# Layer 1 decay matrices: full log-decay difference from one row-tiled F32R matmul per four heads, with its constants moved into the unused Q0 space

A Trainium2 kernel in Tile, reviewed for correctness before it was run.

## The reference

~~~python
import math
import jax, jax.numpy as jnp
from jax import lax
import numpy as np
D_MODEL = 1024
BATCH = 1
SEQ = 256
DEPTH = 2
GRID_W = 64
CTX_LEN = 256
N_MOD = 9
D_FF = 2816
CONV_CH = D_MODEL
CONV_K = 31
DN_DK = 128
DN_DV = 128
DN_HEADS = D_MODEL // 128
DN_HK = DN_HEADS * DN_DK
DN_HV = DN_HEADS * DN_DV
SHORT_K = 3
CHUNK = 64
EPS = 1e-6
O_CONV = 0
O_QKV = O_CONV + 2 * CONV_CH
O_Z = O_QKV + 2 * DN_HK + DN_HV
O_AB = O_Z + DN_HV
O_GATE = O_AB + 4 * DN_HEADS
N_IN = O_GATE + 2 * D_MODEL
kernel_name = "hybrid_conformer_gdn_prefix_dit"
def _rms(x, g):
    xf = x.astype(jnp.float32)
    y = xf * lax.rsqrt(jnp.mean(xf * xf, axis=-1, keepdims=True) + EPS)
    return y.astype(x.dtype) * g
def _layernorm(x, g, b):
    xf = x.astype(jnp.float32)
    mu = jnp.mean(xf, axis=-1, keepdims=True)
    var = jnp.mean(jnp.square(xf - mu), axis=-1, keepdims=True)
    return ((xf - mu) * lax.rsqrt(var + EPS)).astype(x.dtype) * g + b
def _l2norm(x):
    xf = x.astype(jnp.float32)
    return xf * lax.rsqrt(jnp.sum(xf * xf, axis=-1, keepdims=True) + EPS)
def _modulate(n, shift, scale):
    return n * (1.0 + scale) + shift
def _swiglu(x, w13, w2):
    a, b = jnp.split(x @ w13, 2, axis=-1)
    return (jax.nn.silu(a) * b) @ w2
def _dwconv(x, w):
    k = w.shape[0]
    return lax.conv_general_dilated(
        x, w[:, None, :].astype(x.dtype), window_strides=(1,), padding=[(k // 2, k // 2)],
        dimension_numbers=("NWC", "WIO", "NWC"), feature_group_count=x.shape[-1])
def _conformer_conv(u, rows, dw, dw_b, ln_g, ln_b, proj):
    a, gate = jnp.split(u, 2, axis=-1)
    y = a * jax.nn.sigmoid(gate)
    b, t, ch = y.shape
    y = _dwconv(y.reshape(b * rows, t // rows, ch), dw).reshape(b, t, ch) + dw_b
    y = jax.nn.silu(_layernorm(y, ln_g, ln_b))
    return y @ proj
def _dn_inputs(p_qkv, p_ab, short_w, a_log, dt_bias):
    b, t, _ = p_qkv.shape
    qkv = jax.nn.silu(_dwconv(p_qkv, short_w))
    q, k, v = jnp.split(qkv, [DN_HK, 2 * DN_HK], axis=-1)
    q = _l2norm(q.reshape(b, t, DN_HEADS, DN_DK)) * (DN_DK ** -0.5)
    k = _l2norm(k.reshape(b, t, DN_HEADS, DN_DK))
    v = v.reshape(b, t, DN_HEADS, DN_DV).astype(jnp.float32)
    ab = p_ab.astype(jnp.float32).reshape(b, t, 2, 2, DN_HEADS)
    g = -jnp.exp(a_log.astype(jnp.float32)) * jax.nn.softplus(ab[:, :, 0] + dt_bias.astype(jnp.float32))
    beta = jax.nn.sigmoid(ab[:, :, 1])
    return q, k, v, g, beta
def _chunk_gdr(q, k, v, g, beta, s0):
    b, t, h, dk = q.shape
    dv = v.shape[-1]
    n = t // CHUNK
    def blocks(a):
        return jnp.moveaxis(a.reshape(b, n, CHUNK, h, *a.shape[3:]), 2, 3)
    q, k, v, g, beta = (blocks(a) for a in (q, k, v, g, beta))
    g = jnp.cumsum(g, axis=-1)
    idx = jnp.arange(CHUNK)
    incl = idx[:, None] >= idx[None, :]
    strict = idx[:, None] > idx[None, :]
    decay = jnp.exp(jnp.where(incl, g[..., :, None] - g[..., None, :], -jnp.inf))
    kb = k * beta[..., None]
    a_mat = jnp.einsum("bnhid,bnhjd->bnhij", kb, k) * decay
    lower = jnp.where(strict, a_mat, 0.0) + jnp.eye(CHUNK, dtype=a_mat.dtype)
    rhs = jnp.concatenate([v * beta[..., None], kb * jnp.exp(g)[..., None]], axis=-1)
    sol = lax.linalg.triangular_solve(lower, rhs, left_side=True, lower=True, unit_diagonal=True)
    u, w = sol[..., :dv], sol[..., dv:]
    qk = jnp.einsum("bnhid,bnhjd->bnhij", q, k) * decay
    def step(s, blk):
        qb, kbk, ub, wb, gb, qkb = blk
        v_new = ub - jnp.einsum("bhck,bhkv->bhcv", wb, s)
        o = (jnp.einsum("bhck,bhkv->bhcv", qb * jnp.exp(gb)[..., None], s)
             + jnp.einsum("bhij,bhjv->bhiv", qkb, v_new))
        g_last = gb[..., -1:]
        s = (s * jnp.exp(g_last)[..., None]
             + jnp.einsum("bhck,bhcv->bhkv", kbk * jnp.exp(g_last - gb)[..., None], v_new))
        return s, o
    xs = tuple(jnp.moveaxis(a, 1, 0) for a in (q, k, u, w, g, qk))
    s_final, o = lax.scan(step, s0, xs)
    o = jnp.moveaxis(jnp.moveaxis(o, 0, 1), 2, 3).reshape(b, t, h, dv)
    return o, s_final
def _scan_dir(q, k, v, g, beta, s0, reverse):
    if reverse:
        q, k, v, g, beta = (jnp.flip(a, axis=1) for a in (q, k, v, g, beta))
    o, s = _chunk_gdr(q, k, v, g, beta, s0)
    return (jnp.flip(o, axis=1) if reverse else o), s
def _merge_out(p, o, rows, conv_dw, conv_dw_b, conv_ln_g, conv_ln_b, conv_proj, dn_onorm, dn_proj, w_out):
    b, t, _ = p.shape
    y_conv = _conformer_conv(p[..., O_CONV:O_QKV], rows, conv_dw, conv_dw_b, conv_ln_g, conv_ln_b, conv_proj)
    z = p[..., O_Z:O_AB].reshape(b, t, DN_HEADS, DN_DV)
    o = _rms(o.astype(p.dtype), dn_onorm) * jax.nn.silu(z)
    y_dn = o.reshape(b, t, DN_HV) @ dn_proj
    g_conv, g_dn = jnp.split(p[..., O_GATE:N_IN], 2, axis=-1)
    return (jax.nn.sigmoid(g_conv) * y_conv + jax.nn.sigmoid(g_dn) * y_dn) @ w_out
def _mixer(n_lat, n_ctx, rows, w_in, conv_dw, conv_dw_b, conv_ln_g, conv_ln_b, conv_proj,
           dn_short, dn_a_log, dn_dt_bias, dn_onorm, dn_proj, w_out, need_ctx_out):
    p_lat = n_lat @ w_in
    p_ctx = n_ctx @ w_in
    ql, kl, vl, gl, bl = _dn_inputs(p_lat[..., O_QKV:O_Z], p_lat[..., O_AB:O_GATE], dn_short, dn_a_log, dn_dt_bias)
    qc, kc, vc, gc, bc = _dn_inputs(p_ctx[..., O_QKV:O_Z], p_ctx[..., O_AB:O_GATE], dn_short, dn_a_log, dn_dt_bias)
    s0 = jnp.zeros((n_ctx.shape[0], DN_HEADS, DN_DK, DN_DV), jnp.float32)
    o_lat = 0.0
    o_ctx = 0.0
    for d, rev in enumerate((False, True)):
        oc, s_ctx = _scan_dir(qc, kc, vc, gc[:, :, d], bc[:, :, d], s0, rev)
        ol, _ = _scan_dir(ql, kl, vl, gl[:, :, d], bl[:, :, d], s_ctx, rev)
        o_lat = o_lat + ol
        o_ctx = o_ctx + oc
    y_lat = _merge_out(p_lat, o_lat, rows, conv_dw, conv_dw_b, conv_ln_g, conv_ln_b, conv_proj, dn_onorm, dn_proj, w_out)
    if not need_ctx_out:
        return y_lat, None
    y_ctx = _merge_out(p_ctx, o_ctx, 1, conv_dw, conv_dw_b, conv_ln_g, conv_ln_b, conv_proj, dn_onorm, dn_proj, w_out)
    return y_lat, y_ctx
def setup_inputs(seed: int = 0) -> dict:
    key = jax.random.key(seed)
    ks = jax.random.split(key, 32)
    def nrm(k, shape, scale=1.0):
        return scale * jax.random.normal(k, shape, jnp.float32)
    dt = jnp.exp(jax.random.uniform(ks[20], (DEPTH, 2, DN_HEADS), jnp.float32, math.log(1e-3), math.log(1e-1)))
    return {
        "x": nrm(ks[0], (BATCH, SEQ, D_MODEL)),
        "c": nrm(ks[1], (BATCH, D_MODEL)),
        "ctx": nrm(ks[2], (BATCH, CTX_LEN, D_MODEL)),
        "c_ctx": nrm(ks[3], (D_MODEL,)),
        "ada_w": nrm(ks[4], (DEPTH, D_MODEL, N_MOD * D_MODEL), 0.5 * D_MODEL ** -0.5),
        "ada_b": nrm(ks[5], (DEPTH, N_MOD * D_MODEL), 0.02),
        "ffn1_norm": 1.0 + nrm(ks[6], (DEPTH, D_MODEL), 0.1),
        "ffn1_w13": nrm(ks[7], (DEPTH, D_MODEL, 2 * D_FF), D_MODEL ** -0.5),
        "ffn1_w2": nrm(ks[8], (DEPTH, D_FF, D_MODEL), D_FF ** -0.5),
        "mix_norm": 1.0 + nrm(ks[9], (DEPTH, D_MODEL), 0.1),
        "w_in": nrm(ks[10], (DEPTH, D_MODEL, N_IN), D_MODEL ** -0.5),
        "conv_dw": nrm(ks[11], (DEPTH, CONV_K, CONV_CH), CONV_K ** -0.5),
        "conv_dw_b": nrm(ks[12], (DEPTH, CONV_CH), 0.02),
        "conv_ln_g": 1.0 + nrm(ks[13], (DEPTH, CONV_CH), 0.1),
        "conv_ln_b": nrm(ks[14], (DEPTH, CONV_CH), 0.02),
        "conv_proj": nrm(ks[15], (DEPTH, CONV_CH, D_MODEL), CONV_CH ** -0.5),
        "dn_short": nrm(ks[16], (DEPTH, SHORT_K, 2 * DN_HK + DN_HV), SHORT_K ** -0.5),
        "dn_a_log": jnp.log(jax.random.uniform(ks[17], (DEPTH, 2, DN_HEADS), jnp.float32, 1.0, 16.0)),
        "dn_dt_bias": dt + jnp.log(-jnp.expm1(-dt)),
        "dn_onorm": 1.0 + nrm(ks[18], (DEPTH, DN_DV), 0.1),
        "dn_proj": nrm(ks[19], (DEPTH, DN_HV, D_MODEL), DN_HV ** -0.5),
        "w_out": nrm(ks[21], (DEPTH, D_MODEL, D_MODEL), D_MODEL ** -0.5),
        "ffn2_norm": 1.0 + nrm(ks[22], (DEPTH, D_MODEL), 0.1),
        "ffn2_w13": nrm(ks[23], (DEPTH, D_MODEL, 2 * D_FF), D_MODEL ** -0.5),
        "ffn2_w2": nrm(ks[24], (DEPTH, D_FF, D_MODEL), D_FF ** -0.5),
        "final_norm": 1.0 + nrm(ks[25], (D_MODEL,), 0.1),
    }
def reference(x, c, ctx, c_ctx, ada_w, ada_b, ffn1_norm, ffn1_w13, ffn1_w2, mix_norm, w_in,
              conv_dw, conv_dw_b, conv_ln_g, conv_ln_b, conv_proj, dn_short, dn_a_log, dn_dt_bias,
              dn_onorm, dn_proj, w_out, ffn2_norm, ffn2_w13, ffn2_w2, final_norm):
    rows = x.shape[1] // GRID_W
    h = x
    hc = ctx
    for l in range(DEPTH):
        last = l == DEPTH - 1
        ml = jnp.split((jax.nn.silu(c) @ ada_w[l] + ada_b[l])[:, None, :], N_MOD, axis=-1)
        mc = jnp.split(jax.nn.silu(c_ctx) @ ada_w[l] + ada_b[l], N_MOD, axis=-1)
        h = h + 0.5 * ml[2] * _swiglu(_modulate(_rms(h, ffn1_norm[l]), ml[0], ml[1]), ffn1_w13[l], ffn1_w2[l])
        hc = hc + 0.5 * mc[2] * _swiglu(_modulate(_rms(hc, ffn1_norm[l]), mc[0], mc[1]), ffn1_w13[l], ffn1_w2[l])
        y_lat, y_ctx = _mixer(
            _modulate(_rms(h, mix_norm[l]), ml[3], ml[4]), _modulate(_rms(hc, mix_norm[l]), mc[3], mc[4]), rows,
            w_in[l], conv_dw[l], conv_dw_b[l], conv_ln_g[l], conv_ln_b[l], conv_proj[l],
            dn_short[l], dn_a_log[l], dn_dt_bias[l], dn_onorm[l], dn_proj[l], w_out[l], not last)
        h = h + ml[5] * y_lat
        h = h + 0.5 * ml[8] * _swiglu(_modulate(_rms(h, ffn2_norm[l]), ml[6], ml[7]), ffn2_w13[l], ffn2_w2[l])
        if not last:
            hc = hc + mc[5] * y_ctx
            hc = hc + 0.5 * mc[8] * _swiglu(_modulate(_rms(hc, ffn2_norm[l]), mc[6], mc[7]), ffn2_w13[l], ffn2_w2[l])
    return _rms(h, final_norm)
_drawn_inputs = setup_inputs
def setup_inputs(seed=0):
    import zlib
    import numpy as np
    out = dict(_drawn_inputs(seed))
    spreads = {}
    factors = {'ctx': 3.493,
     'c_ctx': 5.927,
     'conv_dw_b': 8.0,
     'conv_ln_g': 3.167,
     'conv_ln_b': 8.0,
     'dn_onorm': 3.675,
     'ffn2_norm': 2.708}
    for name, (base, spread) in spreads.items():
        noise = np.random.default_rng([zlib.crc32(name.encode()), seed]).standard_normal(out[name].shape)
        drawn = base * np.exp(spread * noise) if base else spread * noise
        out[name] = __import__('jax').numpy.asarray(drawn.astype(out[name].dtype))
    for name, factor in factors.items():
        out[name] = (out[name] * factor).astype(out[name].dtype)
    return out
~~~

## The kernel before

This version passed the check below.

Parts that the change does not touch are left out, as marked.

~~~python
from contextlib import ExitStack
from itertools import chain
from types import SimpleNamespace
import numpy as np
import concourse.bacc as _bacc
import concourse.bass as bass
from concourse import bass_utils, mybir
from concourse.masks import make_identity, make_lower_triangular, make_upper_triangular
from concourse.tile import TileContext
F32 = mybir.dt.float32
F32R = mybir.dt.float32r
AF = mybir.ActivationFunctionType
ALU = mybir.AluOpType
AX = mybir.AxisListType
PSUM = bass.MemoryType.PSUM
DRAM = bass.MemoryType.DRAM
D, KT, DFF, FT, H = 1024, 8, 2816, 22, 8
T = 512
EPS = 1e-6
FULL = slice(0, T)
STREAM = (slice(0, 256), slice(256, 512))
PLAN = ((0, 2, 3, 4, 4, 5, 6, 7, 9, 11, 15, 15, 16, 16), (6, 7, 8, 9, 10, 11, 12, 13, 14, 15, 15, 16, 17, 18))
MERGE = ((19, 1), (24, 1))
CP = (1000, 0)
HOMES = (0, 0, 0, 0, 288, 288)
PAD = [128, 72]
def blk(b):
    return slice(32 * b, 32 * b + 32)
class Rows(list):
    def __getitem__(self, i):
        return list.__getitem__(self, i[1])[i[0], i[2]] if isinstance(i, tuple) else list.__getitem__(self, i)
class Net:
    def __init__(self, ctx, tc, a, out):
        self.tc, self.nc, self.a, self.out = tc, tc.nc, a, out
        nc = tc.nc
        pool = lambda name, bufs, **kw: ctx.enter_context(tc.tile_pool(name=name, bufs=bufs, **kw))
# ... lines 37 to 50 left out
        cst = lambda name, n=128: self.cp.tile([128, n], F32, name=name)
# ... lines 52 to 66 left out
    def left(self, name, bufs=1):
        return self.tc.tile_pool(name=name, bufs=bufs, side="left", reuse_waits="tile")
    def right(self, name, bufs=1):
        return self.tc.tile_pool(name=name, bufs=bufs, side="right", reuse_waits="tile")
    def psm(self):
        return self.pm.tile([128, 512], F32, tag="pm", name="pm")
    def psx(self):
        return self.px.tile([128, 512], F32, tag="px", name="px")
    def w512(self, name):
        return self.wk.tile([128, 512], F32, tag="w512", name=name, bufs=4)
# ... lines 77 to 81 left out
    def beside(self, jobs, calls):
        self.bg, self.rate, self.credit = jobs, len(jobs) / calls, 0.0
    def split(self, hi, lo, x):
        nc = self.nc
        nc.scalar.activation(out=hi, in_=x, func=AF.Copy)
        nc.vector.tensor_tensor(out=lo, in0=x, in1=hi.bitcast(F32), op=ALU.subtract)
    def weights(self, src, nk, pool=None, parts=None):
        nc = self.nc
        if parts:
            out = tuple(self.wp.tile([128, 8, 128], F32R, tag=t, name=t) for t in ("whi", "wlo"))
# ... lines 92 to 95 left out
        raw = self.rawp.tile([128, 8, 128], F32, tag="raw", name="raw")
        nc.sync.dma_start(out=raw[:, :nk, :], in_=src.rearrange("(k p) m -> p k m", p=128))
        kw = dict(bufs=4) if pool else {}
        hi, lo = ((pool or self.wp).tile([128, 8, 128], F32R, tag=t, name=t, **kw) for t in ("whi", "wlo"))
# ... lines 100 to 103 left out
    def halve(self, src, key):
        nc = self.nc
        self.parts[key] = parts = [self.dp.tile([128, 1024], F32, name=f"{n}_{key[0]}_{key[1]}") for n in ("hi", "lo")]
        def job():
            raw = self.rawp.tile([128, 8, 128], F32, tag="raw", name="raw")
            nc.sync.dma_start(out=raw, in_=src.rearrange("(k p) m -> p k m", p=128))
            hi, lo = (self.wp.tile([128, 8, 128], F32R, tag=t, name=t) for t in ("whi", "wlo"))
# ... lines 111 to 116 left out
        return [job, store]
    def column(self, src, col, parts=None):
        nk, k0, out = src.shape[0] // 128, 0, []
        if parts:
# ... lines 121 to 124 left out
        return out
    def mm3(self, ps, w, x, tok, n=None):
        nc = self.nc
        n = n or w[-1][1] + w[-1][2]
        for (wh, wl), k0, g in w:
            for j in range(g):
                k = k0 + j
                for p, (u, v) in enumerate(((wh, x[0]), (wh, x[1]), (wl, x[0]))):
                    nc.tensor.matmul(ps, lhsT=u[:, j, :], rhs=v[:, k, tok], start=k == 0 and p == 0, stop=k == n - 1 and p == 2)
    def project(self, src, col, x, tok, parts=None):
        ps = self.psm()
        w = self.column(src, col, parts)
        self.mm3(ps[:, tok], w, x, tok)
        return ps
    def project_halves(self, specs, x, after=None):
        ps = [self.psm() for _ in specs]
        ws = [self.column(src, col) for src, col in specs]
# ... lines 142 to 147 left out
    def rows_to_cols(self, pieces, name, bufs=None):
# ... lines 149 to 158 left out
        cols = self.vp.tile([128, tot], F32, tag=name, name=name, **({} if bufs is None else dict(bufs=bufs))) if bufs != 0 else self.w512(name)[:, :tot]
        nc.vector.tensor_copy(out=cols, in_=ps[:, :tot])
        return cols
    def start(self, pool):
        nc, a = self.nc, self.a
        self.h = self.hp.tile([128, KT, T], F32, tag="h", name="h")
        xs, ss = [], self.sp.tile([128, 4], F32, tag="ss", name="ss", bufs=1)
        for t in range(4):
            src = (a["ctx"], a["x"])[t // 2][0]
            x = pool.tile([128, 1024], F32, tag="tok", name="xtok")
            nc.scalar.dma_start(out=x, in_=src[(t % 2) * 128:(t % 2) * 128 + 128, :])
            xs.append(x)
        self.decay, self.dtb = (self.cp.tile([128, 2, 2, 8], F32, name=n) for n in ("decay", "dtb"))
# ... lines 172 to 178 left out
        self.sc = self.cp.tile([128, 8, 32], F32, name="sc")
# ... lines 180 to 182 left out
        for t, x in enumerate(xs):
            junk = pool.tile([128, 1024], F32, tag="junk", name="junk", bufs=1)
# ... lines 185 to 193 left out
    def layer(self, l):
# ... lines 195 to 200 left out
        y.mods = vp.tile([128, 9, 8, 2], F32, tag="mods", name="mods")
        y.nA = vp.tile([128, 3, 8, 2], F32, tag="nA", name="nA")
        y.gate = vp.tile([128, 3, 8, 2], F32, tag="gate", name="gate")
        return y
    def mixer_vectors(self, y):
# ... lines 206 to 208 left out
        y.cdw = vp.tile([128, 31, 8], F32, tag="cdw", name="cdw", bufs=1)
# ... lines 210 to 236 left out
    def ada_now(self, y, part, pool):
# ... lines 238 to 240 left out
        for k in (0, 4):
            for m in range(2):
                c0 = m * 1024 + part * 256
                wt = pool.tile([128, 4, 256], F32, tag="adaw", name="adaw", bufs=10)
# ... lines 245 to 251 left out
    def ada(self, y, mods):
        nc = self.nc
        w = self.a["ada_w"][y.l]
        def job(m, r, k, st):
            wt = self.rawp.tile([128, 2, 512], F32, tag="raw", name="adaw")
            c0 = m * 1024 + r * 512
            nc.sync.dma_start(out=wt, in_=w[k * 128:(k + 2) * 128, c0:c0 + 512].rearrange("(k p) c -> p k c", p=128))
            if k == 0:
                st.acc = self.bgp.tile([128, 2, 512], F32, tag="aacc", name="aacc", bufs=2)
# ... lines 261 to 279 left out
    def sums(self):
        self.all = self.wk.tile([128, 512], F32, tag="acc", name="acc", bufs=1)
        self.acc = [self.all[:, st] for st in STREAM]
    def sq_add(self, m, s):
# ... lines 284 to 287 left out
        t = self.wk.tile([128, 256], F32, tag="sq", name="sq", bufs=2)
        nc.scalar.activation(out=t, in_=self.h[:, m, STREAM[s]], func=AF.Square)
        nc.vector.tensor_tensor(out=self.acc[s], in0=self.acc[s], in1=t, op=ALU.add)
    def token_rstd(self, acc, count, ps=None):
        nc = self.nc
        nt = acc.shape[-1] // 128
# ... lines 294 to 297 left out
    def token_pow(self, ss, count):
        nc = self.nc
        nt = ss.shape[-1]
        ms = self.sp.tile([128, 4], F32, tag="ms", name="ms")
        nc.vector.tensor_scalar(out=ms[:, :nt], in0=ss, scalar1=1.0 / count, scalar2=EPS, op0=ALU.mult, op1=ALU.add)
        rs = self.sp.tile([128, 4], F32, tag="rs", name="rs")
# ... lines 304 to 313 left out
    def open_norm(self):
        self.np_ctx = ExitStack()
        pool = self.np_ctx.enter_context(self.right("np"))
        self.n = (pool.tile([128, KT, T], F32R, name="nh"), pool.tile([128, KT, T], F32R, name="nl"))
        pool.tile([128, ((288 - next(self.homes) - 32) % 512 + 32) // 4], F32, name="home")
    def norm(self, y, q, s, bc=None, ks=range(KT)):
        nc = self.nc
        nh, nl = self.n
        st = STREAM[s]
        bc = bc if bc is not None else self.rstd(self.acc[s], D)[:, :256]
        for k in ks:
            t1 = self.wk.tile([128, 256], F32, tag="t1", name="t1", bufs=3)
            nc.vector.scalar_tensor_tensor(out=t1, in0=self.h[:, k, st], scalar=y.nA[:, q, k, s:s + 1], in1=bc,
                                           op0=ALU.mult, op1=ALU.mult)
            B = y.mods[:, 3 * q, k, s:s + 1]
            nc.scalar.activation(out=nh[:, k, st], in_=t1, func=AF.Identity, bias=B)
            nc.vector.scalar_tensor_tensor(out=nl[:, k, st], in0=t1, scalar=B, in1=nh[:, k, st].bitcast(F32),
                                           op0=ALU.add, op1=ALU.subtract)
    def update_h(self, y, q, ps, m, s):
        st = STREAM[s]
# ... lines 334 to 358 left out
    def ffn(self, y, q, streams, nxt, jobs, ahead=()):
# ... lines 360 to 365 left out
        with self.left("gp") as gp, self.left("bgp") as self.bgp:
            if len(streams) == 1:
                gp.tile(PAD, F32, name="home")
            gh = gp.tile([128, FT, T], F32R, name="gh")
            gl = gp.tile([128, FT, T], F32R, name="gl")
# ... lines 371 to 373 left out
            for f in range(FT):
                pa = ahead.pop(0) if ahead else self.project(w13, f * 128, x, tok)
                pb = ahead.pop(0) if ahead else self.project(w13, DFF + f * 128, x, tok)
                t = self.w512("silu")[:, tok]
                nc.scalar.activation(out=t, in_=pa[:, tok], func=AF.Silu)
                nc.vector.tensor_tensor(out=t, in0=t, in1=pb[:, tok], op=ALU.mult)
                self.split(gh[:, f, tok], gl[:, f, tok], t)
            xctx.close()
            self.residual(y, q, w2, (gh, gl), streams, nxt, 1)
    def short_conv(self, y, ps, m, tok, outs):
        nc = self.nc
        w = [y.dns[:, j * 24 + m:j * 24 + m + 1] for j in range(3)]
        t = self.w512("sconv")
        d3 = t[:, tok].rearrange("p (s t) -> p s t", t=256)
        x = ps[:, tok].rearrange("p (s t) -> p s t", t=256)
# ... lines 389 to 394 left out
    def cols(self, name):
        return self.sp.tile([128, 2, 4, 8], F32, tag="tk_" + name, name=name, bufs=1)
    def decays(self, y, ps):
        nc, sp = self.nc, self.sp
        flat = lambda x: x.rearrange("p d t h -> p (d t h)")
        ab = self.w512("ab")
        nc.vector.tensor_copy(out=ab[:32, :], in_=ps[:32, :])
        pt = self.psx()
        for t in range(4):
            nc.tensor.transpose(pt[:, t * 32:(t + 1) * 32], ab[:32, t * 128:(t + 1) * 128], self.ident[:32, :32])
        pv = pt[:, :128].rearrange("p (t x d h) -> p x d t h", t=4, x=2, d=2)
        x, g, e = self.cols("x"), self.cols("g"), self.cols("e")
        y.beta = self.cols("beta")
        nc.vector.tensor_tensor(out=x, in0=pv[:, 0], in1=self.dtb[:, y.l].unsqueeze(2).to_broadcast([128, 2, 4, 8]), op=ALU.add)
        for d in range(2):
            nc.scalar.activation(out=y.beta[:, d], in_=pv[:, 1, d], func=AF.Tanh, scale=0.5)
        nc.vector.tensor_scalar(out=flat(y.beta), in0=flat(y.beta), scalar1=0.5, scalar2=0.5, op0=ALU.mult, op1=ALU.add)
        nc.vector.scalar_tensor_tensor(out=flat(e), in0=flat(x), scalar=-1.0, in1=flat(x), op0=ALU.mult, op1=ALU.min)
        nc.scalar.activation(out=flat(e), in_=flat(e), func=AF.Exp)
        nc.scalar.activation(out=flat(e), in_=flat(e), func=AF.Ln, bias=self.ones[:, 0:1])
        nc.vector.scalar_tensor_tensor(out=flat(x), in0=flat(x), scalar=0.0, in1=flat(e), op0=ALU.max, op1=ALU.add)
        nc.vector.tensor_tensor(out=g, in0=x, in1=self.decay[:, y.l].unsqueeze(2).to_broadcast([128, 2, 4, 8]), op=ALU.mult)
        yield
        pg = self.psx()
        for d in range(2):
            nc.tensor.matmul(pg[:, d * 32:(d + 1) * 32], lhsT=self.tri[d], rhs=flat(g)[:, d * 32:(d + 1) * 32], start=True, stop=True)
        nc.tensor.matmul(pg[:, 64:128], lhsT=self.ones, rhs=flat(g), start=True, stop=True)
        y.gc = gc = x
        gl, y.egc, y.egl, y.kd = e, self.cols("egc"), self.cols("egl"), self.cols("kd")
        nc.vector.tensor_copy(out=flat(gc), in_=pg[:, :64])
        nc.vector.tensor_copy(out=flat(gl), in_=pg[:, 64:128])
        nc.scalar.activation(out=flat(y.egc), in_=flat(gc), func=AF.Exp)
        nc.scalar.activation(out=flat(y.egl), in_=flat(gl), func=AF.Exp)
        nc.vector.tensor_tensor(out=flat(gl), in0=flat(gl), in1=flat(gc), op=ALU.subtract)
        nc.scalar.activation(out=flat(y.kd), in_=flat(gl), func=AF.Exp)
        yield
        ps = self.psx()
        if y.l == 0:
            nc.tensor.transpose(ps[:64, :128], flat(gc), self.ident)
            sb = self.w512("gr")[:64, :128]
            nc.vector.tensor_copy(out=sb, in_=ps[:64, :128])
            y.rows = self.dp.tile([64, 128], F32, name=f"grow{y.l}")
            nc.sync.dma_start(out=y.rows, in_=sb)
        else:
            both = self.w512("gr")[:, :128]
            self.split(both[:, :64].bitcast(F32R), both[:, 64:], flat(gc))
            nc.tensor.transpose(ps[:, :128], both, self.ident)
            nc.vector.tensor_tensor(out=y.rows, in0=y.heads.unsqueeze(2).to_broadcast([128, 8, 128]),
                                    in1=ps[:, :128].unsqueeze(1).to_broadcast([128, 8, 128]), op=ALU.mult)
        y.ngc = self.cols("r")
        nc.vector.tensor_scalar(out=flat(y.ngc), in0=flat(gc), scalar1=-1.0, scalar2=None, op0=ALU.mult)
    def decay_matrices(self, y, R):
        nc = self.nc
        for s in range(2 if y.l == 0 else 0):
            for d in range(2):
                r0 = d * 32 + s * 16
                nc.gpsimd.dma_start(out=R[s][:, d].rearrange("p t h i -> p (t h i)"),
                                    in_=y.rows[r0:r0 + 16, :].rearrange("a b -> (a b)").partition_broadcast(128))
        for s in range(2):
            for d in range(2):
                for tt in range(2):
                    t = 2 * s + tt
                    e = R[s][:, d, tt]
                    if y.l == 0:
                        nc.vector.tensor_tensor(out=e, in0=e, in1=self.cap[d].unsqueeze(1).to_broadcast([128, 8, 128]), op=ALU.add)
                    for hs in (slice(0, 4), slice(4, 8)) if y.l else ():
                        ps = self.psx()
                        nc.tensor.matmul(ps, lhsT=y.pick[:, d * 4 + t, :], rhs=y.rows[:, hs].rearrange("p h i -> p (h i)"), start=True, stop=True)
                        nc.vector.tensor_tensor(out=e[:, hs], in0=ps.rearrange("p (h i) -> p h i", h=4),
                                                in1=self.cap[d].unsqueeze(1).to_broadcast([128, 4, 128]), op=ALU.add)
                    for h in range(8):
                        nc.scalar.activation(out=e[:, h], in_=e[:, h], func=AF.Exp, bias=y.ngc[:, d, t, h:h + 1])
                    yield
    def inverse_norms(self, y, ss):
        nc, sp = self.nc, self.sp
        both = y.l == 0
        sb = self.w512("ssb")
        if both:
            nc.vector.tensor_copy(out=sb, in_=ss)
        else:
            nc.vector.tensor_copy(out=sb[:64, :256], in_=ss[:64, :256])
            nc.vector.tensor_copy(out=sb[:, 256:], in_=ss[:, 256:])
        pt = self.psx()
        r, u = self.cols("r"), self.cols("g")
        y.rk, y.rq = r[:, 0], r[:, 1]
        for t in range(4):
            np_ = 128 if both or t >= 2 else 64
            nc.tensor.transpose(pt[:, t * 128:t * 128 + np_], sb[:np_, t * 128:(t + 1) * 128], self.ident[:np_, :np_])
        pv = pt.rearrange("p (t x q r) -> p x t q r", t=4, x=2, q=2)
        if not both:
            nc.vector.memset(u[:, 1, 0:2], 1.0)
        for x_, (s1, s2) in enumerate(((1.0, EPS), (128.0, 128.0 * EPS))):
            t0 = 0 if both or x_ == 0 else 2
            for q in range(2):
                nc.vector.tensor_scalar(out=u[:, x_, t0:, q * 4:q * 4 + 4], in0=pv[:, x_, t0:, q, 0:4],
                                        scalar1=s1, scalar2=s2, op0=ALU.mult, op1=ALU.add)
        flat = lambda x: x.rearrange("p d t h -> p (d t h)")
        w = self.cols("e")
        r, u, w = flat(r), flat(u), flat(w)
        nc.scalar.activation(out=w, in_=u, func=AF.Ln)
        nc.scalar.activation(out=r, in_=w, func=AF.Exp, scale=-0.5)
        nc.vector.tensor_tensor(out=w, in0=r, in1=r, op=ALU.mult)
        nc.vector.scalar_tensor_tensor(out=w, in0=w, scalar=-0.5, in1=u, op0=ALU.mult, op1=ALU.mult)
        nc.vector.scalar_tensor_tensor(out=r, in0=w, scalar=1.5, in1=r, op0=ALU.add, op1=ALU.mult)
        rkb = y.rk.unsqueeze(1).to_broadcast([128, 2, 4, 8])
        y.nb, y.ns = self.cols("nb"), self.cols("ns")
        two = lambda x: x.rearrange("p d t h -> p d (t h)")
        nc.vector.tensor_tensor(out=y.beta, in0=y.beta, in1=rkb, op=ALU.mult)
        nc.vector.scalar_tensor_tensor(out=two(y.nb), in0=two(y.beta), scalar=-1.0, in1=two(rkb), op0=ALU.mult, op1=ALU.mult)
        nc.vector.tensor_tensor(out=y.ns, in0=y.nb, in1=y.egc, op=ALU.mult)
    def gram(self, y, R, K, Q, pool, psp):
        nc = self.nc
        for t in range(4):
# ... lines 508 to 510 left out
            if need_q:
                pt = pool.tile([128, 2, 8, 128], F32, tag="m8", name="pt")
            for h2 in range(4):
                ps = self.psx()
                for j in range(2):
                    h = h2 * 2 + j
                    nc.tensor.matmul(ps[:, j * 128:(j + 1) * 128], lhsT=K[s][:, h, tok], rhs=K[s][:, h, tok], start=True, stop=True)
                    if need_q:
                        nc.tensor.matmul(ps[:, 256 + j * 128:256 + (j + 1) * 128], lhsT=K[s][:, h, tok], rhs=Q[s][:, h, tok], start=True, stop=True)
                hs = slice(h2 * 2, h2 * 2 + 2)
                e = R[s][:, :, tt, hs, :]
                for x in ((1, 0) if need_q else (0,)):
                    src = ps[:, x * 256:x * 256 + 256].rearrange("p (h i) -> p h i", h=2).unsqueeze(1).to_broadcast([128, 2, 2, 128])
                    nc.vector.tensor_tensor(out=pt[:, :, hs, :] if x else e, in0=src, in1=e, op=ALU.mult)
            if need_q:
                nc.sync.dma_start(out=psp[t], in_=pt.rearrange("p d h i -> p (d h i)"))
    def solve(self, y, R, pool, beside):
        nc = self.nc
        dv = nc.vector
        m8 = lambda name: pool.tile([128, 2, 32, 32], F32, tag="m8", name=name)
        nbu = self.sp.tile([128, 2, 32], F32, tag="nbu", name="nbu", bufs=1)
        dv.transpose(out=nbu.rearrange("p d i -> p (d i)"), in_=y.nb.rearrange("p d t h -> p (d t h)"))
        G = m8("G")
        for s in range(2):
            for b in range(4):
                for d in range(2):
                    nc.scalar.activation(out=G[blk(b), d, s * 16:(s + 1) * 16, :],
                                         in_=R[s][blk(b), d, :, :, blk(b)].rearrange("p t h i -> p (t h) i"), func=AF.Copy)
                if b % 2:
                    beside()
        M = m8("M")
        dv.transpose(out=M[:, 0], in_=G[:, 0].rearrange("p u i -> p i u"))
        dv.transpose(out=M[:, 1].rearrange("p a b -> p b a"), in_=G[:, 1].rearrange("p u i -> p i u"))
        dv.tensor_tensor(out=M[:, 0], in0=M[:, 0], in1=nbu[:, 0].unsqueeze(2).to_broadcast([128, 32, 32]), op=ALU.mult)
        dv.tensor_tensor(out=M[:, 1], in0=M[:, 1], in1=nbu[:, 1].unsqueeze(1).to_broadcast([128, 32, 32]), op=ALU.mult)
        X = m8("X")
        nc.gpsimd.memset(X, 0.0)
        dv.memset(X.rearrange("p d a b -> p d (a b)")[:, :, 0:1024:33], 1.0)
        for k in range(31):
            r, c = 31 - k, k + 1
            tmp = [pool.tile([128, 256], F32, tag=f"tmp{d}", name="tmp", bufs=1)[:, :r * c].rearrange("p (r c) -> p r c", r=r)
                   for d in range(2)]
            for d in range(2):
                dv.tensor_tensor(out=tmp[d], in0=M[:, d, k + 1:, k:k + 1].to_broadcast([128, r, c]),
                                 in1=X[:, d, k:k + 1, 0:c].to_broadcast([128, r, c]), op=ALU.mult)
            for d in range(2):
                dv.tensor_tensor(out=X[:, d, k + 1:, 0:c], in0=X[:, d, k + 1:, 0:c], in1=tmp[d], op=ALU.add)
        XT = m8("XT")
# ... lines 559 to 561 left out
    def merge_blocks(self, y, R, X, XT, pool, xpool, beside):
        nc = self.nc
        dv = nc.vector
        XN = xpool.tile([128, 32, 64], F32, name="XN")
        XB = xpool.tile([128, 2, 32, 32], F32, name="XB")
        nc.gpsimd.memset(XN[blk(0), :, 32:], 0.0)
        nc.gpsimd.memset(XN[blk(3), :, :32], 0.0)
        for d in range(2):
            dv.transpose(out=XB[:, d].rearrange("p u j -> p j u"), in_=X[:, d].rearrange("p a b -> p b a") if d == 0 else X[:, d])
        j0 = (0, 32, 0, 32)
        for d, bs in ((0, (0, 1)), (1, (2, 3))):
            for b in bs:
                nc.scalar.activation(out=XN[blk(b), :, j0[b]:j0[b] + 32], in_=XB[blk(b), d], func=AF.Copy)
        Y = pool.tile([128, 32, 64], F32, tag="m8", name="Y")
        nbf = y.nb.rearrange("p d t h -> p (d t h)")
        bm = self.sp.tile([128, 2, 32], F32, tag="bm", name="bm", bufs=1)
        for d in range(2):
            for b in range(4):
                if b % 2 != d:
                    nc.gpsimd.tensor_copy(out=bm[blk(b), 0], in_=nbf[blk(b), d * 32:(d + 1) * 32])
            hs = slice(64, 128) if d == 0 else slice(0, 64)
            nc.gpsimd.tensor_copy(out=bm[hs, 1], in_=nbf[hs, d * 32:(d + 1) * 32])
        at = lambda d, u: (R[u // 16], d, (u % 16) // 8, u % 8)
        def Rb(d, u, p, c):
# ... lines 586 to 588 left out
        for g in range(2):
            py = self.psx()
            for v in range(16):
                u = g * 16 + v
# ... lines 593 to 623 left out
        for g in range(4):
            py = self.psx()
            for v in range(8):
                u = g * 8 + v
                for d in range(2):
                    F, S = half[d], half[1 - d]
# ... lines 630 to 635 left out
        for g in range(4):
            px = self.psx()
            for v in range(8):
                u = g * 8 + v
                for d in range(2):
                    F, S = half[d], half[1 - d]
# ... lines 642 to 644 left out
            for d in range(2):
                F, S = half[d], half[1 - d]
                nc.scalar.activation(out=R[g // 2][F, d, g % 2, :, S], in_=px[F, :].rearrange("p (v j) -> p v j", j=64), func=AF.Copy)
    def scan(self, y, S, R, K, qsp, V, o, psp, pool, beside):
        nc = self.nc
        tile = lambda name, bufs: pool.tile([128, 4, 128], F32, tag=name, name=name, bufs=bufs)
# ... lines 651 to 708 left out
        def update(g):
# ... lines 710 to 713 left out
            if g.need_o:
# ... lines 715 to 717 left out
                if g.first:
                    nc.scalar.activation(out=o[:, g.t, g.hs, :], in_=four(po), func=AF.Copy)
                else:
                    nc.vector.tensor_tensor(out=o[:, g.t, g.hs, :], in0=four(po), in1=o[:, g.t, g.hs, :], op=ALU.add)
            if g.first:
                nc.scalar.activation(out=S[g.d][:, g.hs, :], in_=four(p), func=AF.Copy)
            elif not g.last:
                for j in range(4):
# ... lines 726 to 735 left out
    def conv(self, y, glu, ysp, ysum, pool, tok):
        nc = self.nc
        ctx = tok.start == 0
        for k in range(KT):
            x = pool.tile([128, 8, 94], F32, tag="cx", name="cx")
# ... lines 741 to 752 left out
            o = pool.tile([128, 512], F32, tag="cy", name="cy")
# ... lines 754 to 765 left out
    def conv_norm(self, y, ysp, ysum, tok, tile, yh, yl):
        nc = self.nc
        pm = self.psx()
        nc.tensor.matmul(pm[:, tok], lhsT=self.ones, rhs=ysum[:, tok], start=True, stop=True)
        mean = tile("h", 6, "mean", F32)[:, tok]
        nc.vector.tensor_scalar(out=mean, in0=pm[:, tok], scalar1=1.0 / D, scalar2=None, op0=ALU.mult)
        acc, ts = ysum[:, tok], []
        for k in range(KT):
# ... lines 774 to 777 left out
            nc.sync.dma_start(out=t, in_=ysp[k][:, tok])
            nc.vector.tensor_tensor(out=t, in0=t, in1=mean, op=ALU.subtract)
            if k == 0:
                nc.scalar.activation(out=acc, in_=t, func=AF.Square)
            else:
                q = self.w512("ysq")[:, tok]
                nc.scalar.activation(out=q, in_=t, func=AF.Square)
                nc.vector.tensor_tensor(out=acc, in0=acc, in1=q, op=ALU.add)
# ... lines 786 to 789 left out
        for k in range(KT):
            if k % 4 == 0:
                yield
            t = self.w512("yn")[:, tok]
            nc.vector.scalar_tensor_tensor(out=t, in0=ts[k], scalar=y.lng[:, k:k + 1], in1=r, op0=ALU.mult, op1=ALU.mult)
            nc.scalar.activation(out=t, in_=t, func=AF.Silu, bias=y.lnb[:, k:k + 1])
            yh.append(tile("h", k, "yh", F32R))
            yl.append(tile("l", k, "yl", F32R))
            self.split(yh[k][:, tok], yl[k][:, tok], t)
        yield
    def out_norm(self, y, o, s, zsp, oh, ol):
        nc = self.nc
        st, ts = STREAM[s], slice(2 * s, 2 * s + 2)
        so = self.sp.tile([128, 2, 8], F32, tag="so", name="so")
        for q in range(2):
            hs = slice(4 * q, 4 * q + 4)
            for tt in range(2):
                for h in range(4 * q, 4 * q + 4):
                    sq = self.wk.tile([128, 256], F32, tag="sq", name="osq", bufs=2)[:, :128]
                    nc.scalar.activation(out=sq, in_=o[:, 2 * s + tt, h, :], func=AF.Square, accum_out=so[:, tt, h:h + 1])
            sv, rq = so[:, :, hs], y.rq[:, ts, hs]
            nc.vector.tensor_tensor(out=sv, in0=sv, in1=rq, op=ALU.mult)
            nc.vector.scalar_tensor_tensor(out=sv, in0=sv, scalar=1.0 / 128, in1=rq, op0=ALU.mult, op1=ALU.mult)
            nc.vector.tensor_scalar(out=sv, in0=sv, scalar1=EPS, scalar2=None, op0=ALU.add)
            nc.gpsimd.tensor_tensor(out=sv, in0=sv, in1=self.mhalf[:, :8].rearrange("p (t h) -> p t h", t=2), op=ALU.pow)
            nc.vector.tensor_tensor(out=sv, in0=sv, in1=rq, op=ALU.mult)
            nc.vector.tensor_tensor(out=o[:, ts, hs, :], in0=o[:, ts, hs, :], in1=sv.unsqueeze(3).to_broadcast([128, 2, 4, 128]), op=ALU.mult)
            for h in range(4 * q, 4 * q + 4):
                z = self.wk.tile([128, 256], F32, tag="t1", name="z", bufs=3)
                nc.sync.dma_start(out=z, in_=zsp[h][:, st])
                ps = self.psx()
                for tt in range(2):
                    nc.tensor.transpose(ps[:, tt * 128:(tt + 1) * 128], o[:, 2 * s + tt, h, :], self.ident)
                nc.vector.scalar_tensor_tensor(out=z, in0=ps[:, :256], scalar=y.onorm, in1=z, op0=ALU.mult, op1=ALU.mult)
                self.split(oh[:, h, st], ol[:, h, st], z)
    def mixer(self, y, nxt):
        nc, a, l = self.nc, self.a, y.l
        w_in = a["w_in"][l]
        streams = (0, 1) if l == 0 else (1,)
        tok = FULL if l == 0 else STREAM[1]
        dram = lambda name, cols: self.dp.tile([128, cols], F32, name=f"{name}_{l}")
        hsp = dram("hsp", KT * T)
        psp = [dram(f"psp{t}", 2048) for t in range(4)]
        qsp = [dram(f"q{s}", 2048) for s in range(2)]
        zsp, asp, bsp, glu, ysp, msp = ([dram(f"{nm}{k}", T) for k in range(8)] for nm in ("z", "ga", "gb", "glu", "y", "m"))
        x, xctx = self.n, self.np_ctx
        stacks = {n: ExitStack() for n in ("conv", "k", "m8", "q", "xn", "o", "post", "scan", "oh", "m", "pad")}
        opn = lambda n, side, bufs=1: stacks[n].enter_context(side(n, bufs))
        kp = opn("k", self.left)
        R = [kp.tile([128, 2, 2, 8, 128], F32, name=f"R{s}") for s in range(2)]
        K = [kp.tile([128, 8, 256], F32, name=f"K{s}") for s in range(2)]
        m8 = opn("m8", self.left, 2)
        qp = opn("q", self.left)
        Q = [qp.tile([128, 8, 256], F32, name=f"Q{s}") for s in range(2)]
        cpool = opn("conv", self.right, 2)
        ahead = self.project_halves([(w_in, 6144), (w_in, 1024), (w_in, 0)], x)
        if l == 1:
            pair = m8.tile([128, 2, 8, 128], F32R, tag="m8", name="rows")
            y.rows, y.pick = pair[:, 0], pair[:, 1]
            y.heads, which = (self.sp.tile([128, 8], F32, tag=nm, name=nm, bufs=1) for nm in ("heads", "which"))
            nc.vector.tensor_reduce(out=y.heads, in_=self.ident.rearrange("p (x h) -> p h x", h=8), axis=AX.X, op=ALU.add)
            nc.vector.tensor_reduce(out=which, in_=self.ident.rearrange("p (x u h) -> p u x h", u=8, h=8), axis=AX.XY, op=ALU.add)
            nc.vector.tensor_copy(out=y.pick, in_=which.unsqueeze(2).to_broadcast([128, 8, 128]))
        steps = chain(self.decays(y, ahead.pop(0)), self.decay_matrices(y, R))
        for k in range(KT):
            next(steps)
            pg = ahead.pop(0) if ahead else self.project(w_in, 1024 + k * 128, x, tok)
            pa = ahead.pop(0) if ahead else self.project(w_in, k * 128, x, tok)
            t_ = self.w512("glu")
            nc.scalar.activation(out=t_[:, tok], in_=pg[:, tok], func=AF.Tanh, scale=0.5)
            nc.vector.scalar_tensor_tensor(out=t_[:, tok], in0=t_[:, tok], scalar=1.0, in1=pa[:, tok], op0=ALU.add, op1=ALU.mult)
            nc.sync.dma_start(out=glu[k][:, tok], in_=t_[:, tok])
        nc.sync.dma_start(out=hsp, in_=self.h.rearrange("p k t -> p (k t)"))
        ss = self.psx()
        def sums(r, sq4, sqs):
            for g, tk in enumerate(sqs):
                nc.tensor.matmul(ss[32 * g:32 * g + 32, tk], lhsT=self.sel[:, 31 - r:63 - r], rhs=sq4[:, g, tk],
                                 start=r == 0, stop=r == 3, tile_position=(0, 32 * g))
        wait = []
        for r in range(4):
            sq4 = m8.tile([128, 4, 512], F32, tag="m8", name="sq4")
            sqs = []
            for kq, h in ((0, r), (0, r + 4), (1, r), (1, r + 4)):
                next(steps, None)
                tk = tok if kq else FULL
                ps = self.project(w_in, (3072, 2048)[kq] + h * 128, x, tk)
                outs = [((K, Q)[kq][s][:, h, :], STREAM[s]) for s in (streams if kq else (0, 1))]
# ... lines 877 to 883 left out
        def gate(dst, col, fn, sc, k):
            ps = self.project(w_in, col + k * 128, x, tok, self.parts.get((l, col + k * 128)))
            t_ = self.w512("gz")
            nc.scalar.activation(out=t_[:, tok], in_=ps[:, tok], func=fn, scale=sc)
            nc.scalar.dma_start(out=dst[k][:, tok], in_=t_[:, tok])
        def value(h):
            ps = self.project(w_in, 4096 + h * 128, x, FULL, self.parts.get((l, 4096 + h * 128)))
            late.append((h, self.short_conv(y, ps, 16 + h, FULL, None)))
            if len(late) > 2:
                v_tokens(*late.pop(0))
        def v_tokens(h, vt):
            pt = self.psx()
            for t in range(4):
                nc.tensor.transpose(pt[:, t * 128:(t + 1) * 128], vt[:, t * 128:(t + 1) * 128], self.ident)
            if h == 0:
                V.append(self.hp.tile([128, 4, 1024], F32, tag="h", name="V"))
# ... lines 900 to 910 left out
        for s in streams:
            nc.sync.dma_start(out=qsp[s], in_=Q[s].rearrange("p h t -> p (h t)"))
        self.gram(y, R, K, Q, m8, psp)
        stacks["q"].close()
        X, XT = self.solve(y, R, m8, lambda: some(1))
        before, every = MERGE[l]
        some(before - 6)
        points = iter(range(12))
        self.merge_blocks(y, R, X, XT, m8, opn("xn", self.left), lambda: some(next(points) % every == 0))
        some(len(todo))
        for args in late:
            v_tokens(*args)
        ysum = self.wk.tile([128, 512], F32, tag="acc", name="ysum", bufs=1)
# ... lines 924 to 927 left out
        stacks["xn"].close()
        stacks["m8"].close()
        o = opn("o", self.right).tile([128, 4, 8, 128], F32, name="o")
        if l == 0:
            opn("pad", self.right).tile(PAD, F32, name="home")
        post = opn("post", self.right)
        ytile = lambda part, k, name, dt: post.tile([128, T], dt, tag=f"{part}{k}", name=name)
        yh, yl = Rows(), Rows()
        spool = opn("scan", self.right)
        S = [spool.tile([128, 8, 128], F32, name=f"S{d}") for d in range(2)]
        def load(src, name):
            t_ = self.w512(name)
            nc.sync.dma_start(out=t_[:, tok], in_=src[:, tok])
            return t_[:, tok]
        oh, ol, mh, ml = [None] * 4
        def branch(m, gate, w, parts, last):
            g, other = load(gate[m], "g"), load(msp[m], "other") if last else None
            ps = self.project(w[l], m * 128, parts, tok)
            nc.vector.scalar_tensor_tensor(out=g, in0=g, scalar=1.0, in1=ps[:, tok], op0=ALU.add, op1=ALU.mult)
            if last:
                nc.vector.tensor_tensor(out=g, in0=g, in1=other, op=ALU.add)
                self.split(mh[:, m, tok], ml[:, m, tok], g)
            else:
                nc.sync.dma_start(out=msp[m][:, tok], in_=g)
        norm = self.conv_norm(y, ysp, ysum, tok, ytile, yh, yl)
        step = lambda: next(norm)
        conv = [lambda m=m: branch(m, asp, a["conv_proj"], (yh, yl), False) for m in range(KT)]
        dn = [lambda m=m: branch(m, bsp, a["dn_proj"], (oh, ol), True) for m in range(KT)]
        beside = {}
        for i, f in zip(PLAN[l], [step] * 6 + conv):
# ... lines 958 to 961 left out
        self.h = self.hp.tile([128, KT, T], F32, tag="h", name="h")
        nc.sync.dma_start(out=self.h.rearrange("p k t -> p (k t)"), in_=hsp)
        op, mpool = opn("oh", self.left), opn("m", self.left)
        if l == 1:
            op.tile(PAD, F32, name="home")
        oh, ol = (op.tile([128, KT, T], F32R, name=nm) for nm in ("oh", "ol"))
        mh, ml = (mpool.tile([128, KT, T], F32R, name=nm) for nm in ("mh", "ml"))
# ... lines 969 to 979 left out
    def out_tile(self, m):
# ... lines 981 to 983 left out
        o = self.wk.tile([128, 256], F32, tag="t1", name="fin", bufs=3)
# ... lines 985 to 1040 left out
ORDER = ("x", "c", "ctx", "c_ctx", "ada_w", "ada_b", "ffn1_norm", "ffn1_w13", "ffn1_w2", "mix_norm", "w_in", "conv_dw",
         "conv_dw_b", "conv_ln_g", "conv_ln_b", "conv_proj", "dn_short", "dn_a_log", "dn_dt_bias", "dn_onorm", "dn_proj",
         "w_out", "ffn2_norm", "ffn2_w13", "ffn2_w2", "final_norm")
def kernel(**inputs):
    arrays = {n: np.ascontiguousarray(np.asarray(inputs[n])) for n in ORDER}
    nc = _bacc.Bacc("TRN2", target_bir_lowering=False, num_devices=1)
    aps = {n: nc.dram_tensor(n + "_in", v.shape, mybir.dt.from_np(v.dtype), kind="ExternalInput").ap()
           for n, v in arrays.items()}
    out = nc.dram_tensor("out_0_dram", arrays["x"].shape, F32, kind="ExternalOutput").ap()
# ... lines 1050 to 1055 left out
~~~

## The change

In layer 1 the pairwise difference gc_i − gc_j is to come straight out of the tensor engine. Each token tile gets a 32-row contraction: half the rows carry ones against gc_i, the other half carry −gc_j against ones, each as a hi/lo F32R split and masked by head. The bias then disappears, so one Exp over all eight heads replaces eight small activations. The small operands live in the space that layer 1's unused Q0 tile held, so the layout of the left stack stays the same.

~~~diff
--- before.py
+++ after.py
@@ -435,13 +435,25 @@
             nc.vector.tensor_copy(out=sb, in_=ps[:64, :128])
             y.rows = self.dp.tile([64, 128], F32, name=f"grow{y.l}")
             nc.sync.dma_start(out=y.rows, in_=sb)
         else:
-            both = self.w512("gr")[:, :128]
-            self.split(both[:, :64].bitcast(F32R), both[:, 64:], flat(gc))
-            nc.tensor.transpose(ps[:, :128], both, self.ident)
-            nc.vector.tensor_tensor(out=y.rows, in0=y.heads.unsqueeze(2).to_broadcast([128, 8, 128]),
-                                    in1=ps[:, :128].unsqueeze(1).to_broadcast([128, 8, 128]), op=ALU.mult)
+            hi, lo = self.cols("r"), y.lo
+            self.split(hi.bitcast(F32R), lo, gc)
+            for d in range(2):
+                cat = self.w512("gr")[:, :128]
+                cv = cat.rearrange("p (t x z h) -> p t x z h", t=4, x=2, z=2)
+                for z, v in enumerate((hi, lo)):
+                    nc.vector.tensor_copy(out=cv[:, :, :, z, :], in_=v[:, d].unsqueeze(2).to_broadcast([128, 4, 2, 8]))
+                if d:
+                    ps = self.psx()
+                nc.tensor.transpose(ps[:, :128], cat, self.ident)
+                nc.vector.tensor_scalar(out=y.left[:, d], in0=ps[:, :128], scalar1=y.isj, scalar2=y.isi, op0=ALU.mult, op1=ALU.add)
+                w = self.w512("gw")[:, :128]
+                nc.vector.tensor_scalar(out=w, in0=ps[:, :128], scalar1=y.isi, scalar2=y.isj, op0=ALU.mult, op1=ALU.subtract)
+                nc.vector.tensor_tensor(out=y.right[:, d], in0=y.heads.unsqueeze(2).to_broadcast([128, 8, 128]),
+                                        in1=w.unsqueeze(1).to_broadcast([128, 8, 128]), op=ALU.mult)
+        if y.l:
+            return
         y.ngc = self.cols("r")
         nc.vector.tensor_scalar(out=flat(y.ngc), in0=flat(gc), scalar1=-1.0, scalar2=None, op0=ALU.mult)
     def decay_matrices(self, y, R):
         nc = self.nc
@@ -458,12 +470,15 @@
                     if y.l == 0:
                         nc.vector.tensor_tensor(out=e, in0=e, in1=self.cap[d].unsqueeze(1).to_broadcast([128, 8, 128]), op=ALU.add)
                     for hs in (slice(0, 4), slice(4, 8)) if y.l else ():
                         ps = self.psx()
-                        nc.tensor.matmul(ps, lhsT=y.pick[:, d * 4 + t, :], rhs=y.rows[:, hs].rearrange("p h i -> p (h i)"), start=True, stop=True)
+                        nc.tensor.matmul(ps, lhsT=y.left[blk(t), d, :], rhs=y.right[blk(t), d, hs].rearrange("p h i -> p (h i)"),
+                                         start=True, stop=True, tile_position=(32 * t, 0))
                         nc.vector.tensor_tensor(out=e[:, hs], in0=ps.rearrange("p (h i) -> p h i", h=4),
                                                 in1=self.cap[d].unsqueeze(1).to_broadcast([128, 4, 128]), op=ALU.add)
-                    for h in range(8):
+                    if y.l:
+                        nc.scalar.activation(out=e, in_=e, func=AF.Exp)
+                    for h in range(0 if y.l else 8):
                         nc.scalar.activation(out=e[:, h], in_=e[:, h], func=AF.Exp, bias=y.ngc[:, d, t, h:h + 1])
                     yield
     def inverse_norms(self, y, ss):
         nc, sp = self.nc, self.sp
@@ -839,18 +854,21 @@
         R = [kp.tile([128, 2, 2, 8, 128], F32, name=f"R{s}") for s in range(2)]
         K = [kp.tile([128, 8, 256], F32, name=f"K{s}") for s in range(2)]
         m8 = opn("m8", self.left, 2)
         qp = opn("q", self.left)
-        Q = [qp.tile([128, 8, 256], F32, name=f"Q{s}") for s in range(2)]
+        if l == 1:
+            y.left, spare = qp.tile([128, 2, 128], F32R, name="left"), qp.tile([128, 7, 256], F32, name="spare")
+        Q = [None if l > s else qp.tile([128, 8, 256], F32, name=f"Q{s}") for s in range(2)]
         cpool = opn("conv", self.right, 2)
         ahead = self.project_halves([(w_in, 6144), (w_in, 1024), (w_in, 0)], x)
         if l == 1:
-            pair = m8.tile([128, 2, 8, 128], F32R, tag="m8", name="rows")
-            y.rows, y.pick = pair[:, 0], pair[:, 1]
-            y.heads, which = (self.sp.tile([128, 8], F32, tag=nm, name=nm, bufs=1) for nm in ("heads", "which"))
+            y.right = m8.tile([128, 2, 8, 128], F32R, tag="m8", name="right")
+            spare = spare[:, 0]
+            y.heads, both, y.lo = spare[:, :8], spare[:, 8:10], spare[:, 64:128].rearrange("p (d t h) -> p d t h", d=2, t=4)
             nc.vector.tensor_reduce(out=y.heads, in_=self.ident.rearrange("p (x h) -> p h x", h=8), axis=AX.X, op=ALU.add)
-            nc.vector.tensor_reduce(out=which, in_=self.ident.rearrange("p (x u h) -> p u x h", u=8, h=8), axis=AX.XY, op=ALU.add)
-            nc.vector.tensor_copy(out=y.pick, in_=which.unsqueeze(2).to_broadcast([128, 8, 128]))
+            y.isi, y.isj = both[:, 0:1], both[:, 1:2]
+            nc.vector.tensor_reduce(out=y.isi, in_=self.ident.rearrange("p (t x c) -> p x t c", t=4, x=2)[:, 0], axis=AX.XY, op=ALU.add)
+            nc.vector.tensor_scalar(out=y.isj, in0=y.isi, scalar1=-1.0, scalar2=None, op0=ALU.add)
         steps = chain(self.decays(y, ahead.pop(0)), self.decay_matrices(y, R))
         for k in range(KT):
             next(steps)
             pg = ahead.pop(0) if ahead else self.project(w_in, 1024 + k * 128, x, tok)
~~~

## The check

The check is the build for the chip, then a run in the instruction-level simulator with its race detector on. The run must end, and the outputs must be finite and agree with the reference within bounds. The ways it can end:

A. it passes
B. a data race: two accesses to the same memory (SBUF, PSUM or DRAM) that nothing orders, a PSUM bank conflict among them
C. a semaphore race: a wait that different increments can meet, or an increment or clear that is not ordered with a wait and can change what the wait sees
D. deadlock or hang: instructions wait on each other for ever, whether the build finds the cycle, the simulator stops, or the run times out
E. NaN or inf turns up in an output or on the way
F. wrong values: finite, but they differ from the reference by more than the check allows
G. a read of memory that was never written or still holds another tile's data, or an access out of bounds
H. the build refuses the kernel: no space, an operand or instruction that the hardware rules do not allow, or a check of the builder such as low-precision accumulation
I. the chip stops the program with an error

## The review, before the run

**Algebra.** `cat` has columns (t, x, z, h) with strides 32, 16, 8, 1. After the transpose, rows 32t..32t+31 hold tile t.
- `isi` sums ident over columns with x = 0, so it is 1 where p % 32 < 16. `isj = isi - 1` is 0 or −1.
- `y.left` = ps·isj + isi gives 1 on x = 0 rows and −gc_j on x = 1 rows.
- `w` = ps·isi − isj gives gc_i on x = 0 rows and 1 on x = 1 rows.
- `y.heads[p,h]` is 1 where p % 8 = h, so the contraction gives hi_i + lo_i − hi_j − lo_j for head h. With the cap added, this is the exponent that the removed `bias=y.ngc[...]` produced.

**Shapes.**
- `cv[:, :, :, z, :]` is [128,4,2,8] and matches `v[:, d].unsqueeze(2)` broadcast. Both z values fill all 128 columns, so the transpose reads nothing unwritten.
- `spare[:, 64:128]` is 64 = 2·4·8 elements.
- The XY reduction takes [128,4,16] to [128,1].
- lhsT is [32,128], rhs is [32,512], and the output is one bank.

**Numerics.** hi is rounded by the F32R write, and multiplying by −1, 0 or 1 keeps it exact. lo is rounded when `left` and `right` are written, as in the old rows. The error stays near fp32 rounding of gc. Every operand of the new F32R matmuls is written through an F32R tile. The fp32 transpose of the split is the method used before.

**Q0 space.** `left` takes 1 KiB and `spare` 7 KiB per partition, together the 8 KiB of Q0, so Q1 keeps its offset. `None if l > s` drops only Q0 in layer 1. The visible users (`outs`, the `qsp` store) index Q by `streams`, which is (1,) there. `gram` reads Q only under `need_q`, whose definition is not shown.

**Lifetimes.**
- The generators need two yields from `decays`, eight from `decay_matrices` and one final resume, eleven resumes in all. The conv loop gives eight and the r loop up to sixteen, four of them at r = 0.
- All reads of `left`, `right` and `spare` are therefore emitted before the second `sq4` and before `stacks["q"].close()`.
- `right` is the first of the two m8 slots. It is first written at k = 2, before any `sq4`, so the second `sq4` waits only on finished matmuls.
- `hi = self.cols("r")` has one slot. It is read by four copies and released before `inverse_norms` asks for `r`. `y.ngc` is no longer created in layer 1, and its only visible reader is the layer 0 loop.
- `cat` and `w` use four of the short-lived `w512` slots; none is held across a yield.

**PSUM.** The Trainium skill's PSUM page warns that different row tiles writing one bank × quadrant collide. Here each matmul has its own `psx` tile. Before a bank comes round again, a vector add has read it and Tile waits for that read. The second transpose also takes a fresh bank. Each matmul has `start=True` and covers 128 partitions × 512 columns, so no stale accumulation remains.

**Ordering.** The vector engine writes both halves of `e`, then one Exp reads the whole of it in place. Tile sees both overlaps. Partial writes into `spare` are tracked by range, and only written parts are read.

**Least trust.** `tile_position=(32 * t, 0)` on F32R operands, above all t = 3 at partition 96. The TensorE page allows row positions 0/32/64/96 that match the operands' start partitions, and these do: lhsT and rhs both start at 32t and the output starts at 0. The PSUM page says float32r forces the full column group, which M = 128 satisfies. A builder rule against F32R row tiles is the remaining risk. Second comes a use of Q0 or `y.rows` in lines not shown.

Chances: A 87, B 2, C 1, D 2, E 1, F 2, G 1, H 4, I 0.

Forecast: A.

## The result

The version passed the check. It also gave the right result on a Trainium2 chip.

## An earlier try

An earlier version of this change was refused by the build:

~~~text
ValueError: Not enough space for pool "bgp" with 8 kb per partition, max_allocated=0 in MemoryType.SB. There was 6.9375 kb per partition left
  Pool allocated at kernel.py:366
  line 1065, in kernel: with ExitStack() as ctx:
~~~

From that version to this one:

~~~diff
--- before.py
+++ after.py
@@ -430,33 +430,35 @@
         yield
         ps = self.psx()
         if y.l == 0:
             nc.tensor.transpose(ps[:64, :128], flat(gc), self.ident)
             sb = self.w512("gr")[:64, :128]
             nc.vector.tensor_copy(out=sb, in_=ps[:64, :128])
             y.rows = self.dp.tile([64, 128], F32, name=f"grow{y.l}")
             nc.sync.dma_start(out=y.rows, in_=sb)
         else:
-            hi, lo = self.cols("hi"), self.cols("lo")
+            hi, lo = self.cols("r"), y.lo
             self.split(hi.bitcast(F32R), lo, gc)
             for d in range(2):
                 cat = self.w512("gr")[:, :128]
                 cv = cat.rearrange("p (t x z h) -> p t x z h", t=4, x=2, z=2)
                 for z, v in enumerate((hi, lo)):
                     nc.vector.tensor_copy(out=cv[:, :, :, z, :], in_=v[:, d].unsqueeze(2).to_broadcast([128, 4, 2, 8]))
                 if d:
                     ps = self.psx()
                 nc.tensor.transpose(ps[:, :128], cat, self.ident)
                 nc.vector.tensor_scalar(out=y.left[:, d], in0=ps[:, :128], scalar1=y.isj, scalar2=y.isi, op0=ALU.mult, op1=ALU.add)
                 w = self.w512("gw")[:, :128]
                 nc.vector.tensor_scalar(out=w, in0=ps[:, :128], scalar1=y.isi, scalar2=y.isj, op0=ALU.mult, op1=ALU.subtract)
                 nc.vector.tensor_tensor(out=y.right[:, d], in0=y.heads.unsqueeze(2).to_broadcast([128, 8, 128]),
                                         in1=w.unsqueeze(1).to_broadcast([128, 8, 128]), op=ALU.mult)
+        if y.l:
+            return
         y.ngc = self.cols("r")
         nc.vector.tensor_scalar(out=flat(y.ngc), in0=flat(gc), scalar1=-1.0, scalar2=None, op0=ALU.mult)
     def decay_matrices(self, y, R):
         nc = self.nc
         for s in range(2 if y.l == 0 else 0):
             for d in range(2):
                 r0 = d * 32 + s * 16
                 nc.gpsimd.dma_start(out=R[s][:, d].rearrange("p t h i -> p (t h i)"),
                                     in_=y.rows[r0:r0 + 16, :].rearrange("a b -> (a b)").partition_broadcast(128))
@@ -847,25 +849,27 @@
         zsp, asp, bsp, glu, ysp, msp = ([dram(f"{nm}{k}", T) for k in range(8)] for nm in ("z", "ga", "gb", "glu", "y", "m"))
         x, xctx = self.n, self.np_ctx
         stacks = {n: ExitStack() for n in ("conv", "k", "m8", "q", "xn", "o", "post", "scan", "oh", "m", "pad")}
         opn = lambda n, side, bufs=1: stacks[n].enter_context(side(n, bufs))
         kp = opn("k", self.left)
         R = [kp.tile([128, 2, 2, 8, 128], F32, name=f"R{s}") for s in range(2)]
         K = [kp.tile([128, 8, 256], F32, name=f"K{s}") for s in range(2)]
         m8 = opn("m8", self.left, 2)
         qp = opn("q", self.left)
-        Q = [qp.tile([128, 8, 256], F32, name=f"Q{s}") for s in range(2)]
+        if l == 1:
+            y.left, spare = qp.tile([128, 2, 128], F32R, name="left"), qp.tile([128, 7, 256], F32, name="spare")
+        Q = [None if l > s else qp.tile([128, 8, 256], F32, name=f"Q{s}") for s in range(2)]
         cpool = opn("conv", self.right, 2)
         ahead = self.project_halves([(w_in, 6144), (w_in, 1024), (w_in, 0)], x)
         if l == 1:
             y.right = m8.tile([128, 2, 8, 128], F32R, tag="m8", name="right")
-            y.left = self.sp.tile([128, 2, 128], F32R, tag="left", name="left", bufs=1)
-            y.heads, both = (self.sp.tile([128, n], F32, tag=nm, name=nm, bufs=1) for nm, n in (("heads", 8), ("both", 2)))
+            spare = spare[:, 0]
+            y.heads, both, y.lo = spare[:, :8], spare[:, 8:10], spare[:, 64:128].rearrange("p (d t h) -> p d t h", d=2, t=4)
             nc.vector.tensor_reduce(out=y.heads, in_=self.ident.rearrange("p (x h) -> p h x", h=8), axis=AX.X, op=ALU.add)
             y.isi, y.isj = both[:, 0:1], both[:, 1:2]
             nc.vector.tensor_reduce(out=y.isi, in_=self.ident.rearrange("p (t x c) -> p x t c", t=4, x=2)[:, 0], axis=AX.XY, op=ALU.add)
             nc.vector.tensor_scalar(out=y.isj, in0=y.isi, scalar1=-1.0, scalar2=None, op0=ALU.add)
         steps = chain(self.decays(y, ahead.pop(0)), self.decay_matrices(y, R))
         for k in range(KT):
             next(steps)
             pg = ahead.pop(0) if ahead else self.project(w_in, 1024 + k * 128, x, tok)
             pa = ahead.pop(0) if ahead else self.project(w_in, k * 128, x, tok)
~~~

## Why

**Space decided the outcome of the earlier try.** That try stopped with `Not enough space for pool "bgp" with 8 kb per partition` and 6.9375 kb left, a shortfall of 1088 bytes per partition.

Compared with the version before the change, it added four tiles to `self.sp`: `hi` and `lo` at 256 bytes each, `left` at 1024 and `both` at 8. It dropped only `which`, at 32. That is about 1.5 KiB of growth, so the older layout would have had roughly 0.4 KiB to spare at this point.

The refused pool belongs to `ffn`, not to the mixer that was edited. This fits `sp` holding its tags across both phases; its creation is left out above.

The passing version adds nothing to `sp`. `hi` reuses the tag `r`, `lo`, `heads` and `both` lie in `spare`, and `left` is in `qp`. By byte count, moving `left` alone would have returned 1024 of the 1088 bytes needed (not run).

**The layout of `qp` stays the same.** `left` is 2·128·4 = 1 KiB and `spare` is 7·256·4 = 7 KiB, together the 8 KiB of `Q0`. `None if l > s` drops only `Q0`, and only in layer 1. Whether a smaller `spare` would also have built is not shown.

**The operands outlive their readers.**
- Resumes 1 and 2 of `steps` end at the yields of `decays`. Resume 3, at k = 2, writes `left` and `right` and reaches the first yield of `decay_matrices`.
- Its eight yields are resumes 3 to 10, and resume 11 ends the chain.
- The conv loop gives eight resumes, and r = 0 gives up to four through `next(steps, None)`. The last matmul is therefore traced during r = 0.
- `right` holds one of two `m8` slots and the `sq4` of r = 0 takes the other. The `sq4` of r = 1 needs one of these two slots freed, and every reader of `right` precedes it in code.
- `stacks["q"].close()` comes later still.

**The sum is right.**
- On rows with x = 0, `left` is 1 and `w` is gc_i.
- On rows with x = 1, `left` is −gc_j and `w` is 0 − (−1) = 1.
- `heads` masks the other heads with zeros, so the result is gc_i − gc_j. That is the exponent the old `bias=y.ngc[:, d, t, h:h + 1]` completed.
- With `op1=ALU.add` in place of `ALU.subtract` in `w`, those rows become −1 and the exponent becomes gc_i + gc_j: finite and wrong (not run).
- Both signs of the difference now pass through the hi/lo split. The passing comparison shows that this precision suffices.

**Row tiles and banks agree.** `lhsT=y.left[blk(t), d, :]` and the `rhs` slice both start at partition 32t, and `tile_position=(32 * t, 0)` says the same. A slice from another tile would pair the wrong tokens or break the match that the TensorE page of the Trainium skill requires (not run).

Each matmul writes its own `psx` tile, and a vector add reads that tile. Before the slot is used again, Tile waits for that read. Two row tiles therefore do not write one bank with nothing ordering them.

**Not settled.** The number of `px` buffers and the lines that define `need_q` are left out. The runs show that they cause no failure here, but the lines themselves cannot be checked. No run shows the speed gained.

## On a chip

The version also gave the right result on a Trainium2 chip, so the row-tiled F32R matmuls, including the one at partition 96, are confirmed for that run. The check counts a PSUM bank conflict as a data race, but nothing shown says whether its race detector sees collisions between row tiles of one engine; the Trainium skill's PSUM page reports error 1004 for them, or silently wrong sums at one or two columns per matmul. Nothing shown says how many chip runs were made.

## The review in hindsight

The forecast of A was right. The deciding steps were the row-by-row algebra of `left` and `w`, the count of eleven resumes against the second `sq4`, and the match of `tile_position` to the operands' start partitions. The runs agree with all three.

One count was off without effect: `hi` is read by two copies and by the subtract in `split`, not by four copies. There is one real gap. Space was checked only inside `qp`: "together the 8 KiB of Q0, so Q1 keeps its offset." The effect on `sp` and on pools opened in other phases was never counted, although an earlier form of the same change failed exactly there. The diff allowed the count. The removed line allocates `heads` and `which` in `self.sp`, and the added lines allocate no new tag there, because `cols("r")` already exists and `gw` shares the tag `w512` of `self.wk`. `sp` therefore shrinks by two small tiles, and the `bgp` pool cannot lose room to it.

The chance given to H was tied to a rule against F32R row tiles, which the build and the chip did not bear out. Space was the better reason for that letter.

## What to carry to other kernels

When a change adds small tiles to a pool that lives across phases, count its bytes per partition against the tightest pool of every phase, not only the phase being edited. The refusal here came from an `ffn` pool after an edit to the mixer. When operands move into the space of an unused tile, check that the total size is kept, and that every reader is traced before that pool closes and before the next tile needs the slot. For row-tiled matmuls, check that both operands start at the tile's row partition, and that no two row tiles of one tiling mode write one PSUM bank and quadrant without a wait or an explicit drain between them, since issue order alone lets row tiles overlap.
